# A change to a kernel

A Trainium2 kernel in raw Bass. Each change is traced through the code before it is run; then its result is given, and at the end why.

## The inputs

From the reference program:

~~~python
D_MODEL = 1024
BATCH = 1
SEQ = 512
DEPTH = 2
CHUNK = 64
Q_BLOCK = 128
D_MIX = D_MODEL
N_GROUPS = 4
GROUP_WIDTH = D_MIX // N_GROUPS
HEAD_DIM = 64
GROUP_HEADS = GROUP_WIDTH // HEAD_DIM
MLA_Q_LORA = D_MODEL // 4
MLA_KV_LORA = D_MODEL // 8
MLA_NOPE = HEAD_DIM
MLA_ROPE = HEAD_DIM // 2
MLA_V = HEAD_DIM
ROPE_BASE = 10000.0
DIFF_QK = HEAD_DIM // 2
IDX_HEADS = 8
IDX_DIM = 32
TOPK_MAX = 256
CONV_WIDTH = 3
NUM_BUCKETS = 32
MAX_DISTANCE = 128
N_BIAS_HEADS = 2 * GROUP_HEADS + GROUP_HEADS
NORM_EPS = 1e-6
NEG = -1e30
IN_COLS = sum(w for _, w in IN_SPLITS)
DEPTH_2 = 1
MIX_WIDTH = D_MODEL
N_HEADS = MIX_WIDTH // HEAD_DIM
N_HEADS_B = N_HEADS // 4
N_HEADS_A = N_HEADS - N_HEADS_B
WIDTH_A = N_HEADS_A * HEAD_DIM
WIDTH_B = N_HEADS_B * HEAD_DIM
DILATED_PATTERNS = ((128, 1), (512, 4), (2048, 16))
DIL_BLOCK = 128
MOBA_BLOCK = 256
MOBA_TOPK = 3
MOBA_QCHUNK = 64
N_MEM = 256
CROSS_HEADS = 4
CROSS_HEAD_DIM = D_MODEL // CROSS_HEADS
REL_BUCKETS = 32
def setup_inputs(seed=0):
    out = dict(first_inputs(seed))
    for name, value in second_inputs(seed + 1).items():
        if name != "x":
            out[name + "_2"] = value
    return out
def setup_inputs(seed=0):
    import zlib
    import numpy as np
    out = dict(_drawn_inputs(seed))
    spreads = {}
    factors = {'mla_qa_g': 8.0,
     'mla_kva_g': 7.48,
     'g_out_b_2': 3.321,
     'g_cross_2': 8.0,
     'g_mem_2': 8.0,
     'g_ffn2_2': 3.751}
    for name, (base, spread) in spreads.items():
        noise = np.random.default_rng([zlib.crc32(name.encode()), seed]).standard_normal(out[name].shape)
        drawn = base * np.exp(spread * noise) if base else spread * noise
        out[name] = __import__('jax').numpy.asarray(drawn.astype(out[name].dtype))
    for name, factor in factors.items():
        out[name] = (out[name] * factor).astype(out[name].dtype)
    return out
~~~

## The kernel

This version passes the check below. Parts that the changes do not touch are left out, as marked.

~~~python
from contextlib import ExitStack
import numpy as np
import concourse.bass as bass
from concourse import mybir
P = 128
S = 512
D = 1024
KC = D // P
NT = S // P
NQB = S // P
DEPTH = 2
CHUNK = 64
# ... lines 13 to 16 left out
HD = 64
EPS = 1e-6
NEG = 1e30
TAKEN = -3e38
RING = 4
SLOT = 8 * P
LAYER_SLOTS = 44
# ... lines 24 to 26 left out
P_NORM, P_QA, P_KVA, P_SUBLN, P_CONV, P_LINIT, P_LCOMP, P_LAM = 0, 8, 10, 11, 12, 18, 19, 20
N_PAR = P_LAM + 4 * 32
# ... lines 29 to 32 left out
N_B1, N_B2 = 12, 16
B2_EARLY = 9
F32 = mybir.dt.float32
F32R = mybir.dt.float32r
# ... lines 37 to 44 stand in the diff
TAKE = ("QI0", "QI1", "KR", "KI", "CQ0", "CQ1", "CKV", "BQ0", "BK0", "VT0", "BQ1", "BK1", "UK", "UV", "VT1", "UQ",
        "GT0", "GT1", "GT2", "GT3", "DB0", "VT2", "DB1", "VT3", "SQ0", "SK0", "SQ1", "SK1", "DC0", "DC1",
        "GT4", "GT5", "DH0", "DH1", "GT6", "GT7") + tuple(f"OUT{c}" for c in range(KC))
FILLERS = ("BQ1", "UK0", "UK1", "UV0", "UV1", "BK1", "VN0", "VT1", "UQ0", "UQ1", "GT0", "UQ2", "UQ3", "GT1", "GT2", "GT3", "VN1",
# ... lines 49 to 56 left out
TAKE_FROM = [STREAM.index(name) for name in TAKE]
# ... lines 58 to 76 left out
GROUP_B = 2
# ... lines 78 to 272 left out
def build(nc, x, wstream, params, gains, tab1, tab2, hot1, hot2, rope, ident_in, mem, lines1, lines2, out):
    ctx = ExitStack()
    with ctx:
# ... lines 276 to 283 left out
        def sem(name):
            return ctx.enter_context(nc.semaphore(name))
        def bank(name):
            return ctx.enter_context(nc.psum_tensor(name, [P, S], F32))
        proj = [bank("proj0"), bank("proj1")]
        score = [bank("score0"), bank("score1")]
        turned = [bank("turned0"), bank("turned1")]
        opsum = [bank("o0"), bank("o1")]
        ring = sb("ring", [P, RING, SLOT])
        wlo = over("wlo", "ring", [P, RING, SLOT])
        whi = sb("whi", [P, 2, SLOT])
        xT = sb("xT", [P, KC, S])
# ... lines 296 to 300 left out
        ident = sb("ident", [P, P])
        filled = sb("filled", [P, P])
        ones = over("ones", "filled", [P, P])
        prob = sb("prob", [P, 4, S])
        sq = prob
        pT = sb("pT", [P, 4, S])
# ... lines 307 to 313 left out
        par = sb("par", [P, N_PAR])
# ... lines 315 to 318 left out
        ms = sb("ms", [P, 16])
# ... lines 320 to 361 left out
        xnat = view(NT, D)
# ... lines 363 to 371 left out
        memhi = over("memhi", "arena", [P, KC, MEM], at[0] + 2 * D)
        memlo = over("memlo", "arena", [P, KC, MEM], at[0] + 2 * D + KC * MEM)
        memnat, memT, memN = view(2, D), view(KC, MEM), view(KC, MEM)
        memsq = memN
        o2sq, o2sqB = memnat[:, :, 0:S], memnat[:, :, S:2 * S]
        ckT2, cv2 = view(KC, MEM), view(2, D)
        qhi2, khi2 = over("qhi2", "arena", [P, 2, S], at[0]), over("khi2", "arena", [P, 2, S], at[0] + 2 * S)
        cqT2 = view(KC, S)
        cq_hi2, ck_hi2 = over("cq_hi2", "arena", [P, KC, S], at2 + 2 * D), over("ck_hi2", "arena", [P, KC, MEM], (N_B2 + 1) * S)
        cq_lo2, ck_lo2 = over("cq_lo2", "arena", [P, KC, S], at[0] - KC * S), over("ck_lo2", "arena", [P, KC, MEM], at2 + 6 * D)
        at[0] = at2
        onat = view(NT, D)
        inner_at = B2_EARLY * S
        assert inner_at + 2 * FC * S <= ARENA
        inner_hi = over("inner_hi", "arena", [P, FC, S], inner_at)
        inner_lo = over("inner_lo", "arena", [P, FC, S], inner_at + FC * S)
        wload = [sem(f"wload{s}") for s in range(RING)]
        hi_ready = sem("hi_ready")
        w0_loaded, w0_hi, w0_lo = sem("w0_loaded"), sem("w0_hi"), sem("w0_lo")
# ... lines 391 to 396 stand in the diff
        bias_done, bias_out = sem("bias_done"), sem("bias_out")
        tab_zero, tab_loaded = sem("tab_zero"), [sem("tab1_loaded"), sem("tab2_loaded")]
        ones_filled, ones_set, line_saved = sem("ones_filled"), sem("ones_set"), sem("line_saved")
# ... lines 400 to 404 left out
        mean_ready, root_ready = sem("mean_ready"), sem("root_ready")
# ... lines 406 to 410 left out
        hh_ready, h_ready = sem("hh_ready"), sem("h_ready")
# ... lines 412 to 431 left out
        idx_bank = (score[0], score[1], opsum[0], opsum[1])
        V_BANK = (opsum[0], turned[0], opsum[0], opsum[1])
        UP_BANK = {"UK0": turned[0], "UK1": turned[1], "UV0": opsum[1], "UV1": opsum[0]}
        def turn_bank(g):
            return turned[0] if g < B_STEPS else turned[g % 2]
        def quad_bank(s, u):
# ... lines 438 to 444 stand in the diff
        min_ready, exp_ready = sem("min_ready"), sem("exp_ready")
        rrow_ready, scaled_ready = sem("rrow_ready"), sem("scaled_ready")
        rrow_step = sem("rrow_step")
# ... lines 448 to 464 left out
        halves_of = (slice(0, S // 2), slice(S // 2, S))
# ... lines 466 to 508 left out
                eng.wait_ge(job_done, MIX_JOB[name] + 1)
        final_bank = [proj[FINAL_JOB % 2], proj[1 - FINAL_JOB % 2], score[0], score[1], opsum[0], opsum[1], turned[1],
                      proj[FINAL_JOB % 2]]
# ... lines 512 to 525 stand in the diff
            sp.dma_start(ropes[HD:HD + 32, :, :], rope).then_inc(rope_loaded, 16)
            def save_lines():
                sp.wait_ge(bias_out, 2)
                for heads, lines in ((slice(0, N_B1), lines1), (slice(N_B1, N_B1 + N_B2), lines2)):
# ... lines 530 to 536 stand in the diff
            def load(n, s):
                src = wstream[n] if isinstance(n, int) else wstream[bass.ds(n, 1)].rearrange("a p n -> p (a n)")
                sp.dma_start(ring[:, s, :], src).then_inc(wload[s], 16)
            for L in range(DEPTH):
                for i in range(LAYER_SLOTS):
                    sp.wait_ge(job_done, layer_job(L, JOBS[SLOT_JOB[i]]) + 1)
                    if i == SLOT_OF["UK"]:
                        sp.wait_ge(up_done, L * 4 + 2)
                    if i == SLOT_OF["UV"]:
                        sp.wait_ge(up_done, L * 4 + 4)
                    to = L * LAYER_SLOTS + i + RING
                    load(to - to % LAYER_SLOTS + TAKE_FROM[to % LAYER_SLOTS] if to < FFN1_AT else to, i % RING)
# ... lines 549 to 552 left out
            def load_v(n):
                u, block = (stream_of(n) - PAIR_AT - 4 * KC) % 2, stream_of(n) // 2 * 2
                assert (PAIR_AT + 4 * KC) % 2 == 0
                src = bass.AP(wstream.tensor, block * P * SLOT + u * 4 * P, [[SLOT, P], [P * SLOT, 2], [1, 4 * P]])
                sp.dma_start(ring[:, n % RING, :].rearrange("p (b n) -> p b n", b=2), src).then_inc(wload[n % RING], 16)
# ... lines 558 to 565 left out
            def load_ffn(n0, j0):
                with sp.Fori(0, FC // 2) as i:
                    for s in range(4):
                        sp.wait_ge(job_done, i * 4 + (j0 + s + 1))
                        load(i * 4 + (stream_of(n0) + s + RING), s)
                load2(n0 + 2 * FC, n0 + FFN_SLOTS)
            def load_bias2(heads):
                for h in heads:
                    sp.dma_start(bias2[:, h, :], bass.AP(lines2.tensor, h * FW, [[1, P], [1, S]])).then_inc(bias2_loaded, 16)
            load_bias2(range(B2_EARLY))
            load_ffn(FFN1_AT, FFN1_JOB)
            sp.wait_ge(job_done, FFN1_JOB + FFN_JOBS)
            load_bias2(range(B2_EARLY, N_B2))
            sp.dma_start(memnat, mem.rearrange("(t p) d -> p t d", p=P)).then_inc(mem_loaded, 16)
            load2(PAIR_AT, FFN2_AT)
            load_ffn(FFN2_AT, FFN2_JOB)
            for n in range(8):
                t, half = n // 2, n % 2
                sp.wait_ge(onat_ready[half], t + 1)
                sp.dma_start(out[t * P:(t + 1) * P, half * S:(half + 1) * S], onat[:, t, half * S:(half + 1) * S])\
                    .then_inc(out_saved, 16)
            sp.wait_ge(out_saved, 16 * 8)
        @block.gpsimd
        def _(pool):
            pool.memset(filled[:, :], 1.0).then_inc(ones_filled, 1)
            pool.wait_ge(ones_filled, 1)
            pool.tensor_copy(rounded(ones[:, :]), filled[:, :]).then_inc(ones_set, 1)
            pool.memset(halves[:, :], 0.0).then_inc(ones_set, 1)
            pool.memset(mhalf[:, :], -0.5).then_inc(ones_set, 1)
            pool.memset(tabbuf[:, :], 0.0).then_inc(tab_zero, 1)
            pool.wait_ge(tab_zero, 1)
            pool.wait_ge(ones_set, 3)
            pool.memset(halves[0:HD, 0:1], 1.0).then_inc(ones_set, 1)
            pool.memset(halves[HD:P, 1:2], 1.0).then_inc(ones_set, 1)
            def root(n):
                pool.tensor_tensor(ms[:, 0:n], ms[:, 0:n], mhalf[:, 0:n], ALU.pow).then_inc(root_ready, 1)
            def low_half(s, h, half):
                cols = slice(half * SLOT // 2, (half + 1) * SLOT // 2)
# ... lines 604 to 608 left out
            def norm_root(count):
                pool.wait_ge(mean_ready, count + 1)
                root(NT)
            def add_square(ready, count, c):
# ... lines 613 to 615 left out
                pool.tensor_tensor(sq[:, 3, :], sq[:, 0, :] if c == 1 else sq[:, 3, :], sq_last if c == KC - 1 else sq[:, c % 3, :],
                                   ALU.add).then_inc(sq_added, 1)
# ... lines 618 to 620 left out
            pool.wait_ge(ones_set, 5)
            for half, loaded in enumerate((w0_loaded, wload[0])):
                pool.wait_ge(loaded, 16)
                for q in (2 * half, 2 * half + 1):
                    cols = slice(q * SLOT // 4, (q + 1) * SLOT // 4)
                    pool.tensor_copy(rounded(whi[:, 0, cols]), ring[:, 0, cols]).then_inc(w0_hi if q < 3 else hi_ready, 1)
                cols = slice(half * SLOT // 2, (half + 1) * SLOT // 2)
# ... lines 628 to 643 left out
            def layer(L):
# ... lines 645 to 662 left out
                pool.tensor_tensor(sq[:, 0, :], sq[:, 0, :], sq[:, 1, :], ALU.add).then_inc(latsq_added, 1)
                prepare_after("CKV")
                prepare_after("BQ0")
                pool.wait_ge(mean_ready, L * 2 + 2)
# ... lines 667 to 674 left out
                for h in range(4):
                    pool.tensor_tensor(kA[rows, h, :], krope[rows, 0, :], krope[rows, 1, :], ALU.add).then_inc(kA_ready, 1)
                pool.wait_ge(kA_ready, L * 4 + 4)
                def q_rope(h, part, low):
# ... lines 679 to 686 left out
                    else:
                        pool.tensor_tensor(qA[rows, h, :], qA[rows, h, :], swq[rows, h, :], ALU.add).then_inc(qA_ready, 1)
# ... lines 689 to 700 left out
                def c_bias(a):
# ... lines 702 to 708 left out
                    pool.tensor_tensor(cbias[:, n % 4, 0:width(qb)], index[:, qb - 1, 0:width(qb)],
                                       rising(bias1[:, 8 + 2 * pair + h, :], width(qb)), ALU.add).then_inc(cbias_ready, 1)
# ... lines 711 to 725 left out
            def add_both(L):
                for c in range(1, KC):
# ... lines 728 to 733 left out
                    pool.tensor_tensor(sqg[0], sqg[0], sqg_of(c), ALU.add).then_inc(sqg_added, 1)
# ... lines 735 to 740 left out
            pool.wait_ge(mean_ready, SPREAD_NO[R_FIRST] + 1)
# ... lines 742 to 752 left out
            for s in range(MIX_FILLED):
                p = (s - 6) // 4 if s >= 6 and s % 4 == 2 else 0
                if p == GROUP_B - 1:
                    pool.wait_ge(o2sq_ready, GROUP_B)
                    pool.tensor_tensor(o2sqB[:, 0, :], o2sqB[:, 0, :], o2sqB[:, 1, :], ALU.add).then_inc(o2B_added, 1)
                if p > GROUP_B:
# ... lines 759 to 761 left out
                    pool.tensor_tensor(o2sq[:, 0, :], o2sq[:, 0, :], o2sq[:, 1, :], ALU.add).then_inc(o2sq_added, 1)
                for name in MIX_ENDED[s]:
                    mix_low(name)
                    if name in ("MT1", "MT2", "MT3"):
# ... lines 766 to 769 left out
                        pool.tensor_tensor(memsq[:, 0:2, :], memsq[:, 0:2, :], memsq[:, 2 * n:2 * n + 2, :], ALU.add)\
# ... lines 771 to 774 left out
            pool.wait_ge(mean_ready, SPREAD_NO[R_HEADS] + 1)
# ... lines 776 to 781 left out
            norm_root(len(SPREAD_NO) + 2 * DEPTH)
        @block.tensor
        def _(pe):
            pe.wait_ge(ones_set, 1)
# ... lines 786 to 797 stand in the diff
                n = w.shape[1]
                for t in range(blocks):
                    mm = pe.matmul(to[:, col + n * t:col + n * (t + 1)], chunk[:, t * P:(t + 1) * P], w,
                                   start=(first and t == 0), stop=False, skip_group_check=True)
                return mm
            def norm_sum(n):
                pe.wait_ge(sq_added, (n - 1) * (KC - 1) + (KC - 1))
                add_squares(turned[0], 0, sq[:, 3, :], True).then_inc(sum_done, 1)
            def spread_roots(to, factors, rows=P, row0=0, blocks=NT):
                for t in range(blocks):
                    mm = pe.matmul(to[row0:row0 + rows, t * P:(t + 1) * P], ones[:, 0:rows], factors[:, t, :],
                                   start=True, stop=True)
                return mm
            def spread_parts(to, parts):
                for p in range(2):
                    mm = pe.matmul(to[:, :], rounded(ones[:, :]), rounded(parts[:, p, :]), start=(p == 0), stop=(p == 1))
                return mm
            def norm_spread(r):
                pe.wait_ge(spread_ready, r + 1)
                spread_parts(turned[1], factors[0]).then_inc(spread_done, 1)
            def products(b, s, h, blocks, hi, lo, rhs, first=True, last=True, there=None):
                for n, k in enumerate(blocks):
                    if there is not None:
                        there(k)
                    cols = slice(k % 8 * P, (k % 8 + 1) * P)
                    for p, (w, v) in enumerate(((whi[:, h, cols], hi), (whi[:, h, cols], lo), (wlo[:, s, cols], hi))):
                        mm = pe.matmul(b, rounded(w), rounded(rhs(v, k)), start=(first and n == 0 and p == 0),
                                       stop=(last and n == len(blocks) - 1 and p == 2))
                return mm
# ... lines 827 to 833 stand in the diff
                        cols = slice(k * P, (k + 1) * P)
                        if k < 6:
                            pe.wait_ge(w0_hi, k // 2 + 1)
                        else:
# ... lines 838 to 845 stand in the diff
                            pe.wait_ge(w0_lo, 1)
                        else:
                            pe.wait_ge(lo_ready, 1)
                        mm = pe.matmul(b, rounded(wlo[:, 0, k * P:(k + 1) * P]), rounded(hhi[:, k, :]), start=False,
                                       stop=(n == KC + LOW_LAG - 1))
                mm.then_inc(job_done, 1)
                pe.wait_ge(x1_out, 1)
            def second_job(b):
# ... lines 854 to 860 stand in the diff
                            pe.matmul(b, rounded(whi[:, 1, k * P:(k + 1) * P]), rounded(v[:, k, :]), start=(k == 0 and p == 0),
                                      stop=False)
                    if k == LOW_LAG1:
                        pe.wait_ge(lo_ready, 2)
# ... lines 865 to 875 left out
            for L in range(DEPTH):
# ... lines 877 to 883 left out
                def h_there(k):
                    if k == SUM_CHUNK:
                        norm_sum(L)
                    pe.wait_ge(h_ready, L * KC + (k + 1))
# ... lines 888 to 901 left out
                def raw_slot(name):
                    i = SLOT_OF[name]
                    pe.wait_ge(wload[i % RING], L * (16 * LAYER_SLOTS // RING) + 16 * (i // RING + 1))
# ... lines 905 to 936 left out
                if L == 0:
                    pe.wait_ge(xt_out, 2)
                    pe.wait_ge(xt_out2, 4)
# ... lines 940 to 956 left out
                for n, name in enumerate(IDX_JOBS):
                    for k in range(KC):
# ... lines 959 to 961 left out
                        if (n, k) in LATENT_AT:
# ... lines 963 to 965 left out
                            else:
                                pe.wait_ge(latsq_ready, L * 3 + 3)
                                add_squares(turned[0], NT, sq[:, 2, :]).then_inc(latsum_done, 1)
                for k in range(KC):
                    in_chunk("VT0", k)
                    if k == 2:
                        pe.wait_ge(spread_ready, L * LAYER_ROOTS + (R_LATENT + 1))
                        spread_parts(turned[1], factors[0])
                        spread_parts(turned[0], factors[1]).then_inc(spread_done, 1)
# ... lines 975 to 984 left out
                def up_v(half):
                    w, b = raw_slot("UV"), UP_BANK[f"UV{half}"]
                    for t in range(2):
                        tok = (2 * half + t) * P
# ... lines 989 to 1206 left out
            def kv_chunk(name, k):
# ... lines 1208 to 1215 left out
                if n < KC:
                    cols = slice(k * P, (k + 1) * P)
# ... lines 1218 to 1220 left out
                else:
                    u, t = n % 2, k // 4
                    kk, tok = 4 * u + k % 4, slice(t * P, (t + 1) * P)
# ... lines 1224 to 1344 left out
            for k in range(KC):
# ... lines 1346 to 1352 left out
                if k == 5:
                    pe.wait_ge(o2sq_ready, KC)
                    add_squares(turned[0], 0, sq[:, 0, :]).then_inc(o2sum_done, 1)
# ... lines 1356 to 1372 left out
            spread_parts(turned[0], factors[0]).then_inc(heads_spread, 1)
            late_lows(MIX_JOB["OUT1"], MIXOUT_AT + 1, 3)
            pe.wait_ge(spread_ready, R_HEADS + 1)
            spread_parts(turned[1], factors[1]).then_inc(spread_done, 1)
# ... lines 1377 to 1437 left out
            add_squares(turned[0], 0, sq[:, 3, :], True)
            pe.wait_ge(last_squared, 1)
            add_squares(turned[0], 0, sq_last[:, halves_of[0]], blocks=NT // 2)
            pe.wait_ge(sq_ready, (N_FINAL - 1) * KC + KC)
            add_squares(turned[0], NT // 2, sq_last[:, halves_of[1]], blocks=NT // 2).then_inc(sum_done, 1)
            for n in range(8):
# ... lines 1444 to 1448 left out
                for c in range(4):
                    if t == 0:
                        pe.wait_ge(xg_ready, 4 * half + c + 1)
                    mm = pe.transpose(final_bank[n][:, c * P:(c + 1) * P], yT[:, 4 * half + c, t * P:(t + 1) * P], ident[:, :])
# ... lines 1453 to 1470 stand in the diff
                act.activation(sq[:, c % 3, :] if c < KC - 1 else sq_last, xT[:, c, :], ACT.Square).then_inc(sq_ready, 1)
            def high(src, dst, ready, scale=1.0):
                act.activation(rounded(dst), src, ACT.Copy, scale=scale).then_inc(ready, 1)
            def make_high(s, h, half=None):
                if half is None:
                    high(ring[:, s, :], whi[:, h, :], hi_ready)
                elif half == 0:
                    act.activation(rounded(whi[:, h, 0:SLOT // 2]), ring[:, s, 0:SLOT // 2], ACT.Copy)
                else:
                    high(ring[:, s, SLOT // 2:SLOT], whi[:, h, SLOT // 2:SLOT], hi_ready)
            def make_high2(n, half=None):
                if half != 1:
                    act.wait_ge(wload[n % RING], 16 * (n // RING + 1))
                    slot_used(act, half_before(n))
                make_high(n % RING, half_of(n), half)
            def high_h(c, gain_ap):
                high(xT[:, c, :], hhi[:, c, :], hh_ready, gain_ap)
            def copy_R(spreads):
                act.wait_ge(spread_done, spreads)
                act.activation(R[:, :], turned[1][:, :], ACT.Copy).then_inc(R_ready, 1)
            def softmax_exp(n, i, W, total=None):
                act.wait_ge(min_ready, n)
                act.activation(prob[:, i, 0:W], prob[:, i, 0:W], ACT.Exp, bias=negmax[:, i:i + 1], scale=-1.0,
                               accum_out=rowsum[:, i:i + 1] if total is None else total).then_inc(exp_ready, 1)
            def copy_turned(g, W, turns, pvs, b):
# ... lines 1496 to 1503 stand in the diff
                    act.wait_ge(x0_out, 1)
# ... lines 1505 to 1516 stand in the diff
                act.activation(sqg_of(c), xT[:, c, :], ACT.Square, scale=gain[:, G_FIRST + c:G_FIRST + c + 1])\
                    .then_inc(sqg_ready, 1)
            act.wait_ge(gain_loaded, 16)
            for L in range(DEPTH):
                def take(name):
                    act.wait_ge(job_done, layer_job(L, name) + 1)
                    return proj[bank_of(L, name)]
                def prepare_after(name):
                    for i in PREP.get(name, ()):
                        act.wait_ge(wload[i % RING], L * (16 * LAYER_SLOTS // RING) + 16 * (i // RING + 1))
                        act.wait_ge(job_done, layer_job(L, JOBS[SLOT_JOB[half_before(i)]]) + 1)
                        if i == SLOT_OF["KR"]:
                            at = SLOT_OF["KI"]
                            act.wait_ge(wload[at], L * (16 * LAYER_SLOTS // RING) + 16)
                            act.activation(ring[:, i, :].rearrange("p (k n) -> p k n", n=P)[:, :, 32:64],
                                           ring[:, at, :].rearrange("p (k n) -> p k n", n=P)[:, :, 0:32], ACT.Copy)\
                                .then_inc(kw_ready, 1)
                            act.wait_ge(kw_ready, L + 1)
                        make_high(i % RING, half_of(i))
                if L > 0:
                    act.wait_ge(wload[1], L * (16 * LAYER_SLOTS // RING) + 16)
                    act.wait_ge(job_done, layer_job(L, "QI0"))
# ... lines 1539 to 1545 stand in the diff
                copy_R(L * 2 + 1)
                for n, name in enumerate(("QI0", "QI1")):
                    if L > 0 or n == 1:
                        prepare_after(name)
                    wait_out(act, L, name)
                    high(qidxT[:, n, :], idx_hi[:, n, :], idx_hi_ready)
                if L == 0:
                    for half in range(2):
                        act.wait_ge(bias_done, half + 1)
                        act.activation(linebuf[0:N_B1 + N_B2, half * (FW // 2):(half + 1) * (FW // 2)],
                                       bias_bank[half][0:N_B1 + N_B2, 0:FW // 2], ACT.Copy, scale=-1.0).then_inc(bias_out, 1)
                prepare_after("KR")
                act.wait_ge(kidx_out, L + 1)
                for r in (0, 64, 96):
                    act.activation(kidxT[r:r + 32, :], kidxT[32:64, :], ACT.Copy).then_inc(kidx_moved, 1)
# ... lines 1561 to 1563 left out
                act.activation(krope[HD:HD + 32, 1, :], krope[HD + 32:P, 1, :], ACT.Copy).then_inc(krope_moved, 1)
                act.wait_ge(wi_turned, L + 1)
                act.activation(widx[:, :, :].rearrange("p t h -> p (t h)"), opsum[0][:, 0:8 * NT], ACT.Copy).then_inc(wi_copied, 1)
                prepare_after("CQ0")
                def square_latent(n):
                    wait_out(act, L, LATENTS[n])
                    act.activation(sq[:, n, :], cqn[:, n, :] if n < 2 else ckvn, ACT.Square).then_inc(latsq_ready, 1)
# ... lines 1571 to 1595 left out
                def copy_up_q(h):
# ... lines 1597 to 1599 left out
                    act.activation(swq[HD:HD + 32, h, :], src[96:P, :], ACT.Copy, scale=-(96 ** -0.5)).then_inc(job_free[bank_of(L, name)], 1)
                def copy_up_k(pair):
                    act.wait_ge(up_done, L * 4 + (pair + 1))
                    act.activation(kA[0:HD, 2 * pair, :], UP_BANK[f"UK{pair}"][0:HD, :], ACT.Copy)
                    act.activation(kA[0:HD, 2 * pair + 1, :], UP_BANK[f"UK{pair}"][HD:P, :], ACT.Copy).then_inc(up_out, 1)
# ... lines 1605 to 1643 left out
                for s in range(LAST_STEP):
                    if 2 <= s < FILL_STEPS:
                        for g in step_groups(s - 2):
# ... lines 1647 to 1650 left out
                            act.activation(pT[:, g % 4, 0:W], turn_bank(g)[:, 0:W], ACT.Copy).then_inc(turn_out, 1)
# ... lines 1652 to 1671 left out
                    if s == SQUARE_STEP:
                        for pair in range(2):
                            act.wait_ge(o_free[pair], L * 3 + 1)
                            act.activation(oBsq[:, pair, :], oB[:, pair, :], ACT.Square).then_inc(oBsq_ready, 1)
# ... lines 1676 to 1683 left out
                act.dma_start(par[:, :], params[L + 1]).then_inc(par_loaded, 16)
# ... lines 1685 to 1696 left out
            act.wait_ge(wload[1], 16 * (FFN1_AT // RING + 1))
            act.wait_ge(job_done, FFN1_JOB)
            make_high(1, 1)
            def ffn(j0, n0, f, norm):
                def up_jobs(i, first=False):
                    for s in range(2):
# ... lines 1703 to 1711 left out
                        act.activation(rounded(inner_hi[:, bass.ds(i * 2 + s, 1), :].rearrange("p a n -> p (a n)")
                                               if not isinstance(i, int) else inner_hi[:, 2 * i + s, :]),
                                       tmp[:, s, :], ACT.Copy).then_inc(inner_split, 1)
                def prepare_up(i, s):
                    act.wait_ge(wload[(s + 2) % RING], i * 16 + 16 * ((n0 + s + 2) // RING + 1))
# ... lines 1717 to 1721 left out
                for t in range(3 * KC):
# ... lines 1723 to 1725 left out
                    if t % 3 == 2 and norm == N_FINAL and t // 3 == KC - 1:
                        act.wait_ge(last_out, 1)
                        act.activation(sq_last[:, halves_of[0]], xT[:, KC - 1, halves_of[0]], ACT.Square).then_inc(last_squared, 1)
# ... lines 1729 to 1748 left out
            def after_mix(name):
# ... lines 1750 to 1769 left out
                elif what == "MT":
# ... lines 1771 to 1781 left out
                    act.activation(memsq[:, 2 * n:2 * n + 2, :], memT[:, 2 * n:2 * n + 2, :], ACT.Square).then_inc(memsq_ready, 1)
                elif what == "VN":
# ... lines 1784 to 1787 left out
                    act.activation(v2[:, n % 2, :], opsum[n % 2][:, :], ACT.Copy).then_inc(v_copied, 1)
            for name in MIX_ORDER[:3]:
                after_mix(name)
            def square_heads(p):
# ... lines 1792 to 1794 left out
                to = o2sqB[:, p, :] if p < GROUP_B else sq[:, 0, :] if p == KC - 1 else o2sq[:, min(p - GROUP_B, 1), :]
                act.activation(to, yT[:, PAIR_ORDER[p], :], ACT.Square).then_inc(o2sq_ready, 1)
# ... lines 1797 to 1875 left out
            for t in range(NT):
                act.wait_ge(final_turned, 2 * t + 1)
                act.activation(onat[:, t, 0:S], final_bank[2 * t][:, :], ACT.Copy, scale=ms[:, t:t + 1]).then_inc(onat_ready[0], 1)
            act.wait_ge(par_loaded, 16 * (DEPTH + 1))
        @block.vector
        def _(dve):
            def make_low(s, h, count):
                dve.wait_ge(hi_ready, count)
                dve.tensor_tensor(rounded(wlo[:, s, :]), ring[:, s, :], whi[:, h, :], ALU.subtract).then_inc(lo_ready, 1)
            def make_low2(n):
                make_low(n % RING, half_of(n), split_no(n) + 1)
            def low_h(h8, c, gain_ap):
                dve.wait_ge(hh_ready, h8 + (c + 1))
                dve.scalar_tensor_tensor(rounded(hlo[:, c, :]), xT[:, c, :], gain_ap, hhi[:, c, :], ALU.mult, ALU.subtract)\
                    .then_inc(h_ready, 1)
# ... lines 1891 to 1906 left out
            def split_factors(r, n):
                dve.wait_ge(root_ready, r + 1)
                dve.tensor_copy(rounded(ms[:, 2 * NT:2 * NT + n]), ms[:, 0:n]).then_inc(split_step, 1)
                dve.wait_ge(split_step, 2 * SPLIT_AT.index(r) + 1)
                dve.tensor_tensor(ms[:, 0:n], ms[:, 0:n], ms[:, 2 * NT:2 * NT + n], ALU.subtract).then_inc(split_step, 1)
# ... lines 1912 to 1923 left out
            def norm(n, r, second):
                second()
                dve.wait_ge(sum_done, n)
                mean_squares(turned[0], ((0, 0, NT, D),)).then_inc(mean_ready, 1)
# ... lines 1928 to 1932 left out
            def row_min(i, W, src, bias):
                dve.tensor_tensor_reduce(prob[:, i, 0:W], src[:, 0:W], bias, 1.0, 3e38, ALU.add, ALU.min,
                                         negmax[:, i:i + 1]).then_inc(min_ready, 1)
            def residual(j_done, j, c, scale):
                dve.wait_ge(job_done, j_done)
                dve.scalar_tensor_tensor(xT[:, c, :], proj[j % 2][:, :], scale, xT[:, c, :], ALU.mult, ALU.add)\
# ... lines 1939 to 1943 left out
            def copy_x(c):
                return dve.tensor_copy(xT[:, c, :], x_bank[c][:, :])
            dve.wait_ge(xt_done, 1)
            copy_x(0).then_inc(x0_out, 1)
            dve.wait_ge(x0_out, 1)
            for n, c in enumerate(X_ORDER):
                dve.wait_ge(hh_ready, n + 1)
# ... lines 1951 to 1960 stand in the diff
                .then_inc(gain2_ready, 1)
            for L in range(DEPTH):
                def prepare_after(name):
# ... lines 1964 to 1966 left out
                def take(name):
                    dve.wait_ge(job_done, layer_job(L, name) + 1)
                    return proj[bank_of(L, name)]
# ... lines 1970 to 1973 left out
                for i in range(2):
                    a = P_LAM + 64 * i
                    dve.tensor_tensor_reduce(lamtmp[:, 32 * i:32 * i + 32],
                                             par[:, a:a + 32], par[:, a + 32:a + 64], 1.0, 0.0,
                                             ALU.mult, ALU.add, lam[:, i:i + 1]).then_inc(lam_step, 1)
# ... lines 1979 to 2012 left out
                for i, name in enumerate(IDX_JOBS):
                    for n in IDX_OF[i]:
# ... lines 2015 to 2020 left out
                        else:
                            dve.wait_ge(idx_added, L * IDX_UNITS + (n - 2))
                            dve.scalar_tensor_tensor(index[:, qb - 1, 0:W], relu[:, n % 4, 0:W], w, index[:, qb - 1, 0:W],
                                                     ALU.mult, ALU.add).then_inc(idx_added, 1)
                    if not IDX_OF[i]:
# ... lines 2026 to 2030 left out
                        mean_squares(turned[0], ((0, 0, NT, 256), (NT, NT, NT, 128))).then_inc(mean_ready, 1)
# ... lines 2032 to 2037 left out
                dve.tensor_tensor(lam[:, 6:7], par[:, P_SUBLN:P_SUBLN + 1], par[:, P_LCOMP:P_LCOMP + 1], ALU.mult).then_inc(lam_ready, 1)
                dve.wait_ge(lam_ready, L * 3 + 2)
                dve.tensor_tensor(lam[:, 5:6], lam[:, 4:5], par[:, P_LINIT:P_LINIT + 1], ALU.subtract).then_inc(lam_ready, 1)
# ... lines 2041 to 2074 left out
                def row_scales(s):
# ... lines 2076 to 2078 left out
                    if s < B_STEPS:
# ... lines 2080 to 2084 left out
                        dve.scalar_tensor_tensor(prob[:, i, 0:W], prob[:, i + 1, 0:W], r, prob[:, i, 0:W],
                                                 ALU.mult, ALU.add).then_inc(scaled_ready, 2)
# ... lines 2087 to 2089 left out
                    for b in range(2):
                        dve.tensor_scalar(prob[:, i + b, 0:W], prob[:, i + b, 0:W], rrow[:, i + b:i + b + 1], None, ALU.mult,
                                          ALU.add, accum_out=lamtmp[:, b:b + 1]).then_inc(scaled_ready, 1)
                def o_out(o):
                    branch, pair = "BAC"[o // 2], o % 2
                    dve.wait_ge(pv_done, L * LAYER_GR + 8 * (o + 1))
                    if branch == "B":
                        if pair == 0:
                            dve.wait_ge(kA_ready, L * 4 + 4)
                        dve.tensor_copy(oB[:, pair, :], opsum[pair][:, :]).then_inc(o_free[pair], 1)
                    else:
                        c = pair + 4 * (branch == "C")
                        dve.wait_ge(gate_ready, L * 8 + (c + 1))
                        dve.tensor_tensor(yT[:, c, :], opsum[pair][:, :], yT[:, c, :], ALU.mult).then_inc(o_free[pair], 1)
# ... lines 2104 to 2111 left out
                def conv(i, part):
# ... lines 2113 to 2118 left out
                    if part == 1:
                        dve.wait_ge(conv_step, s0 + 1)
                        dve.tensor_scalar(dC[:, i, :], dU[:, i, :], w[2], None, ALU.mult).then_inc(conv_step, 1)
                        for late in (1, 2):
                            dve.wait_ge(conv_step, s0 + (1 + late))
                            dve.scalar_tensor_tensor(dC[:, i, late:S], dU[:, i, 0:S - late], w[2 - late], dC[:, i, late:S],
                                                     ALU.mult, ALU.add).then_inc(conv_step, 1)
                        dve.wait_ge(conv_step, s0 + 4)
                        dve.tensor_tensor(dC[:, i, :], dC[:, i, :], dB[:, i, :], ALU.mult).then_inc(conv_step, 1)
                def subln_mean():
                    dve.scalar_tensor_tensor(beps, bsum, EPS, bsum, ALU.mult, ALU.mult).then_inc(beps_ready, 1)
# ... lines 2130 to 2468 left out
def _layer_slots(w_in, w_uq, w_ukv, w_out):
# ... lines 2470 to 2478 left out
    cols = [p["c_qidx"]] + [p["c_kidx"]] * 4 + [_pad(p["c_widx"], HD), kr, swap]
# ... lines 2480 to 2506 left out
def kernel(**inputs):
# ... lines 2508 to 2523 left out
    params = np.zeros((DEPTH + 1, P, N_PAR), np.float32)
    for l in range(DEPTH):
# ... lines 2526 to 2529 left out
        params[l, :, P_SUBLN] = np.tile(a["diff_subln_g"][l], 2)
# ... lines 2531 to 2559 left out
~~~

## The check

Each version is built for the chip and then run in the instruction-level simulator with its race detector on. The run must end, and the outputs must be finite and agree with the reference within bounds. A version can fail by a data race, a semaphore race, a deadlock, NaN or inf, wrong values, a read of memory that it has not written, or a refusal by the build. The simulator fills memory that was never written with NaN and refuses most reads of bytes that still belong to an earlier tile.

## Change 1, to the kernel above

~~~diff
--- before.py
+++ after.py
@@ -37,8 +37,10 @@
 ALU = mybir.AluOpType
 ACT = mybir.ActivationFunctionType
 PRE_JOBS = 0
-WARM = 12
-X_ORDER = (1, 2, 3, 4, 5, 6, 7, 0)
+WARM = 6
+X_ORDER = (1, 2, 3, 0, 4, 5, 6, 7)
+TURNS_AFTER = 1
+X_PIECES = ((0, 1, 2, 3), (4, 5, 6, 7))
 STREAM = ("QI0", "QI1", "KI", "KR", "CQ0", "CQ1", "CKV", "BQ0", "BQ1", "BK0", "BK1", "SQ0", "SQ1", "SK0", "SK1",
           "VT0", "VT1", "VT2", "VT3", "GT0", "GT1", "GT2", "GT3", "UQ", "UK", "UV", "GT4", "GT5", "GT6", "GT7",
           "DB0", "DB1", "DC0", "DC1", "DH0", "DH1") + tuple(f"OUT{c}" for c in range(KC))
@@ -391,6 +393,7 @@
         lo_ready, pool_lo_ready = sem("lo_ready"), sem("pool_lo_ready")
         part_done = sem("part_done")
         x_loaded = [sem(f"x_loaded{t}") for t in range(NT)]
+        table_loaded, sq_split = sem("table_loaded"), sem("sq_split")
         ident_loaded, gain_loaded, par_loaded = sem("ident_loaded"), sem("gain_loaded"), sem("par_loaded")
         xsq_ready, xt_done, xt_out, xt_out2 = sem("xsq_ready"), sem("xt_done"), sem("xt_out"), sem("xt_out2")
         x0_out, x1_out, rope_loaded = sem("x0_out"), sem("x1_out"), sem("rope_loaded")
@@ -438,7 +441,7 @@
             return (score[0], score[1], turned[1], opsum[quad_out(s)])[u]
         def score_bank(s, b):
             return quad_bank(s - 1, 2 + b) if 2 <= s < B_STEPS and s % 2 else score[b]
-        x_bank = (proj[0], proj[1], turned[0], turned[1], score[0], score[1], opsum[0], opsum[1])
+        x_bank = (turned[0], proj[1], score[0], score[1], opsum[0], opsum[1], turned[1], turned[0])
         bias_bank = score
         four_banks = (score[0], score[1], turned[0], turned[1])
         score_done = sem("score_done")
@@ -512,14 +515,20 @@
         block = ctx.enter_context(nc.Block())
         @block.sync
         def _(sp):
-            sp.dma_start(par[:, :], params[0]).then_inc(par_loaded, 16)
-            sp.wait_ge(x_loaded[2], 16)
+            sp.dma_start(ident[:, :], ident_in).then_inc(ident_loaded, 16)
+            for i, chunks in enumerate(X_PIECES):
+                cols = slice(chunks[0] * P, (chunks[-1] + 1) * P)
+                for t in range(NT):
+                    sp.dma_start(xnat[:, t, cols], x[t * P:(t + 1) * P, cols]).then_inc(x_loaded[t], 16)
+                if i in (0, len(X_PIECES) - 1):
+                    cols = slice(0, SLOT // 2) if i == 0 else slice(SLOT // 2, SLOT)
+                    sp.dma_start(ring[:, 0, cols], wstream[TAKE_FROM[0]][:, cols]).then_inc(w0_loaded if i == 0 else wload[0], 16)
+            sp.dma_start(ring[:, 1, :], wstream[TAKE_FROM[1]]).then_inc(wload[1], 16)
             sp.wait_ge(tab_zero, 1)
             for n, (tab, hot, heads) in enumerate(((tab1, hot1, slice(0, N_B1)), (tab2, hot2, slice(N_B1, N_B1 + N_B2)))):
                 sp.dma_start(tabbuf[34 * n:34 * n + 34, heads], tab).then_inc(tab_loaded[n], 16)
                 sp.dma_start(hotbuf[34 * n:34 * n + 32, :], hot[0:32, :]).then_inc(tab_loaded[n], 16)
                 sp.dma_start(hotbuf[34 * n + 32:34 * n + 34, :], hot[32:34, :]).then_inc(tab_loaded[n], 16)
-            sp.dma_start(ring[:, 1, :], wstream[TAKE_FROM[1]]).then_inc(wload[1], 16)
             sp.dma_start(gain[:, :], gains).then_inc(gain_loaded, 16)
             for s in range(2, RING):
                 sp.dma_start(ring[:, s, :], wstream[TAKE_FROM[s]]).then_inc(wload[s], 16)
@@ -530,7 +539,7 @@
                     sp.dma_start(lines, linebuf[heads, :]).then_inc(line_saved, 16)
                 sp.wait_ge(line_saved, 32)
                 sp.wait_ge(xt_done, KC)
-                sp.wait_ge(xsq_ready, 4)
+                sp.wait_ge(xsq_ready, 8)
             def load_bias1(heads):
                 for h in heads:
                     sp.dma_start(bias1[:, h, :], bass.AP(lines1.tensor, h * FW, [[1, P], [1, S]])).then_inc(bias1_loaded, 16)
@@ -786,12 +795,16 @@
             for _ in range(WARM):
                 pe.matmul(turned[0][:, 0:P], ones[:, :], ones[:, :], start=True, stop=True)
             pe.wait_ge(ident_loaded, 16)
-            for tok in range(NT):
-                pe.wait_ge(x_loaded[tok], 16)
-                for c in range(KC):
+            def turn_x(piece, tok):
+                pe.wait_ge(x_loaded[tok], 16 * (piece + 1))
+                for c in X_PIECES[piece]:
+                    if c == KC - 1 and tok == 0:
+                        pe.wait_ge(x0_out, 1)
                     mm = pe.transpose(x_bank[c][:, tok * P:(tok + 1) * P], xnat[:, tok, c * P:(c + 1) * P], ident[:, :])
                     if tok == NT - 1:
                         mm.then_inc(xt_done, 1)
+            for tok in range(NT):
+                turn_x(0, tok)
             pe.wait_ge(ones_set, 5)
             def add_squares(to, col, chunk, first=False, blocks=NT, weights=None):
                 w = ones[:, 0:1] if weights is None else weights
@@ -827,7 +840,7 @@
             def chunk_of(v, k):
                 return v[:, k, :]
             def first_job(b):
-                pe.wait_ge(x0_out, 1)
+                turns = [(piece, tok) for piece in range(1, len(X_PIECES)) for tok in range(NT)]
                 for n in range(KC + LOW_LAG):
                     if n < KC:
                         k = X_ORDER[n]
@@ -838,8 +851,13 @@
                             pe.wait_ge(hi_ready, 1)
                         pe.wait_ge(hh_ready, n + 1)
                         pe.matmul(b, rounded(whi[:, 0, cols]), rounded(hhi[:, k, :]), start=(n == 0), stop=False)
+                        if n == 0:
+                            turn_x(*turns.pop(0))
                         pe.wait_ge(h_ready, n + 1)
                         pe.matmul(b, rounded(whi[:, 0, cols]), rounded(hlo[:, k, :]), start=False, stop=False)
+                    for turn_of in turns[:TURNS_AFTER]:
+                        turn_x(*turn_of)
+                    del turns[:TURNS_AFTER]
                     if n >= LOW_LAG:
                         k = X_ORDER[n - LOW_LAG]
                         if k < KC // 2:
@@ -854,7 +872,7 @@
                 pe.wait_ge(hi_ready, 2)
                 for k in range(KC + LOW_LAG1):
                     if k == KC - 2:
-                        pe.wait_ge(xt_out, 1)
+                        pe.wait_ge(xt_out2, 1)
                         norm_spread(R_NORM)
                     if k < KC:
                         for p, v in enumerate((hhi, hlo)):
@@ -1453,18 +1471,16 @@
                 mm.then_inc(final_turned, 1)
         @block.scalar
         def _(act):
-            for t in range(NT):
-                act.dma_start(xnat[:, t, :], x[t * P:(t + 1) * P, :]).then_inc(x_loaded[t], 16)
-                if t == 0:
-                    act.dma_start(ident[:, :], ident_in).then_inc(ident_loaded, 16)
-            for half, loaded in enumerate((w0_loaded, wload[0])):
-                cols = slice(half * SLOT // 2, (half + 1) * SLOT // 2)
-                act.dma_start(ring[:, 0, cols], wstream[TAKE_FROM[0]][:, cols]).then_inc(loaded, 16)
-            def square_x(tok):
-                act.wait_ge(x_loaded[tok], 16)
-                to = (prob, pT)[tok // 2][:, tok % 2 * 2:tok % 2 * 2 + 2, :].rearrange("p a b -> p (a b)")
-                act.activation(to, xnat[:, tok, :], ACT.Square, accum_out=ms[:, tok:tok + 1]).then_inc(xsq_ready, 1)
-            square_x(0)
+            act.dma_start(par[:, :], params[0]).then_inc(par_loaded, 16)
+            act.wait_ge(ones_set, 1)
+            act.activation(prob[:, 3, 0:P], ones[:, :], ACT.Square).then_inc(table_loaded, 1)
+            def square_x(tok, half):
+                act.wait_ge(x_loaded[tok], 16 if half == 0 else 16 * len(X_PIECES))
+                act.activation((prob, pT)[half][:, tok, :], xnat[:, tok, half * S:(half + 1) * S], ACT.Square,
+                               accum_out=ms[:, NT * half + tok:NT * half + tok + 1]).then_inc(xsq_ready, 1)
+            act.wait_ge(table_loaded, 1)
+            for tok in range(NT - 1):
+                square_x(tok, 0)
             def square(n, c):
                 if 3 <= c < KC - 1:
                     act.wait_ge(sq_added, (n - 1) * (KC - 1) + max(1, c - 3))
@@ -1496,8 +1512,6 @@
                 act.wait_ge(turn_done, turns)
                 act.wait_ge(pv_done, pvs)
                 act.activation(pT[:, g % 4, 0:W], b[:, 0:W], ACT.Copy).then_inc(turn_out, 1)
-            square_x(1)
-            square_x(2)
             act.wait_ge(par_loaded, 16)
             for n, c in enumerate(X_ORDER):
                 if c == 0:
@@ -1505,12 +1519,15 @@
                 else:
                     act.wait_ge(xt_done, c + 1)
                 high(xT[:, 0, :] if c == 0 else x_bank[c][:, :], hhi[:, c, :], hh_ready, par[:, P_NORM + c:P_NORM + c + 1])
+                if c == 0:
+                    act.wait_ge(h_ready, 1)
+                    act.activation(xT[:, 1, :], x_bank[1][:, :], ACT.Copy).then_inc(x1_out, 1)
             act.wait_ge(wload[1], 16)
             act.wait_ge(hi_ready, 1)
             make_high(1, 1)
-            act.wait_ge(h_ready, 1)
-            act.activation(xT[:, 1, :], x_bank[1][:, :], ACT.Copy).then_inc(x1_out, 1)
-            square_x(3)
+            square_x(NT - 1, 0)
+            for tok in range(2):
+                square_x(tok, 1)
             def square_first(L, c):
                 if c >= 4:
                     act.wait_ge(sqg_added, L * (KC - 2) + (c - 3))
@@ -1539,7 +1556,7 @@
                     make_high(1, 1)
                 else:
                     act.wait_ge(h_ready, KC)
-                    for c in range(4, KC):
+                    for c in (6, 4, 5, 7):
                         act.activation(xT[:, c, :], x_bank[c][:, :], ACT.Copy).then_inc(xt_out2, 1)
                 if L == 0:
                     prepare_after("QI0")
@@ -1951,10 +1968,15 @@
                 dve.scalar_tensor_tensor(rounded(hlo[:, c, :]), xT[:, 0, :] if c == 0 else x_bank[c][:, :],
                                          par[:, P_NORM + c:P_NORM + c + 1], hhi[:, c, :],
                                          ALU.mult, ALU.subtract).then_inc(h_ready, 1)
+            for tok in (2, 3):
+                dve.tensor_tensor_reduce(pT[:, tok, :], xnat[:, tok, S:D], xnat[:, tok, S:D], 1.0, 0.0, ALU.mult, ALU.add,
+                                         ms[:, NT + tok:NT + tok + 1]).then_inc(xsq_ready, 1)
+            dve.wait_ge(xsq_ready, 8)
+            dve.tensor_scalar(ms[:, NT:2 * NT], ms[:, NT:2 * NT], 1.0 / D, EPS, ALU.mult, ALU.add).then_inc(sq_split, 1)
+            dve.wait_ge(sq_split, 1)
+            dve.scalar_tensor_tensor(ms[:, 0:NT], ms[:, 0:NT], 1.0 / D, ms[:, NT:2 * NT], ALU.mult, ALU.add).then_inc(mean_ready, 1)
             copy_x(3).then_inc(xt_out, 1)
             copy_x(2).then_inc(xt_out, 1)
-            dve.wait_ge(xsq_ready, 4)
-            dve.tensor_scalar(ms[:, 0:NT], ms[:, 0:NT], 1.0 / D, EPS, ALU.mult, ALU.add).then_inc(mean_ready, 1)
             spread_two(R_NORM, NT, (0,))
             dve.wait_ge(gain_loaded, 16)
             dve.tensor_tensor(gain2[:, :], gain[:, G_FIRST:G_FIRST + KC], gain[:, G_FFN1:G_FFN1 + KC], ALU.mult)\
~~~

### Trace

1. Hunks in order.
- Constants: `WARM` 12→6, new `X_ORDER`, `TURNS_AFTER = 1`, and `X_PIECES` with two pieces of four chunks.
- Semaphores `table_loaded` and `sq_split` are added.
- `x_bank`: chunk 0 moves to turned[0], 2/3 to score, 4/5 to opsum, 6 to turned[1], 7 to turned[0].
- SP issues ident, eight x loads (two per `x_loaded[t]`), both halves of ring slot 0 and slot 1. The par load moves to ACT.
- `save_lines` waits `xsq_ready` 8.
- PE: `turn_x(piece, tok)`. Piece 1 runs inside `first_job`. The wait on `x0_out` moves to chunk 7, and the `second_job` wait becomes `xt_out2`.
- ACT: a dummy Square, half-row squares, x1 copied inside the loop, copies in order 6, 4, 5, 7.
- DVE: two half-row reduces, then a two-step mean over ms[:, 0:8].

2. Does the new bank map let the first jobs start safely? When job 0 starts, only its bank needs to be free of x. No chunk sits in proj[0] now, and proj[1] holds chunk 1. The bank of job 0 comes from left-out lines, but the old waits (`x0_out` before job 0, `x1_out` at its end) fit proj[0] then proj[1]. `x1_out` is now raised inside the ACT loop after `h_ready` 1, when chunk 1 has been read by `high` and by DVE. The retained `pe.wait_ge(x1_out, 1)` protects proj[1].

3. Chunks 0 and 7 share turned[0]. Chunk 0 finishes at tok 3 of piece 0, giving `xt_done` 1, and DVE then copies it and raises `x0_out`. Later readers of chunk 0 use `xT[:, 0, :]`. PE reaches c=7, tok=0 in the n=0 trip and waits `x0_out` 1. The warm-up matmuls are earlier TensorE writes to that bank, and MATMULs complete in program order. This reuse is ordered.

4. Can PE and ACT block each other?
- Piece 0 raises `xt_done` to 4. ACT's first four chunks are 1, 2, 3, 0, needing counts 2, 3, 4 and `x0_out`.
- PE n=0: high product of chunk 1, turn (1,0), low product, turn (1,1). n=1: turn (1,2). n=2: turn (1,3), raising `xt_done` to 8. Those trips need `hh_ready` and `h_ready` only up to 3.
- n=3 uses chunk 0, n=4 chunk 4, n=7 chunk 7. ACT's added `h_ready` 1 needs only DVE's first low part.
No cycle appears here.

5. Is turned[1] empty when `norm_spread(R_NORM)` writes it? It holds chunk 6. ACT waits `h_ready` KC, which ends the DVE reads, then copies chunk 6 first and raises `xt_out2` to 1. `second_job` waits for that. The chain to `spread_ready` goes through the DVE mean and the Pool root, neither needing job 1. Chunks 4, 5, 7 are covered by `pe.wait_ge(xt_out2, 4)`, and 2, 3 by `xt_out` 2, before the rest of L=0. That settles the evacuation.

6. The mean arithmetic. ACT writes ms[:, 0:4] for half 0 and ms[:, 4:6] for half 1; DVE writes ms[:, 6:8]. Increments are 3+1+2+2 = 8, and DVE waits 8. The scaled second half plus EPS is stored, `sq_split` 1 is awaited, then first/D is added. The result equals total/D+EPS. The two reduces read only SBUF and follow the argument form of the lambda reduce.

7. Do those DVE reduces read loaded bytes? DVE has no x wait, but it has passed `hh_ready` 8, which needs `xt_done` 8, which needs PE's waits for 32 on every `x_loaded[t]`. At 32 all increments have arrived, so that chain is sound. `save_lines` waits `xsq_ready` 8 and `xt_done` 8 before xnat is reused, so DVE's reads are included.

8. The dummy Square reads `ones` after `ones_set` 1, written by Pool's copy. It writes prob[:, 3, 0:P], and `table_loaded` orders that before `square_x(3, 0)` rewrites the area. par moves to ACT with `par_loaded` 16 awaited before `high`. The ring slot 0 halves keep separate semaphores, `w0_loaded` and `wload[0]`; with two pieces both branches issue.

9. What does a count of 16 on `x_loaded[t]` prove? SP runs:
- i=0: `sp.dma_start(xnat[:, t, cols], ...).then_inc(x_loaded[t], 16)` for t=0..3, columns 0:512;
- ring half;
- i=1: the same four with columns 512:1024, on the same four semaphores.
SP has no wait between the pieces, so for t=0 both DMAs may be in flight. PE's `turn_x(0, 0)` waits `16 * (0 + 1)` = 16 and reads columns 0:512. ACT's `square_x(0, 0)` waits 16 and reads the same bytes.

10. Could same-queue order save it? The Trainium skill's DMA page states that completion is not FIFO per issuing engine. It also names this case: with two DMAs in flight on one semaphore, a wait for the first multiple can pass before the first has landed, because early completions of the second fill the count. For example, 14 engines of piece 0 plus 2 of piece 1 give 16, with two engines' partitions of columns 0:512 still unwritten. The same holds for t=1..3; the four DMAs between only make it rarer. In the old code each `x_loaded[t]` received one DMA, so 16 was exact.

11. Does another wait close this? `ident_loaded` and `ones_set` say nothing about x. ACT's first squares stand behind `table_loaded` only. Nothing holds SP back until piece 0 has landed, so the wait for 16 can be met by different increments. The waits for 32 are exact and do not repair the earlier reads.

12. Weighing. Bank reuse, counts, mean arithmetic and progress all close on printed lines. What remains is `x_loaded[t]` at 16 with two unordered DMA increments, met at PE's first transpose and ACT's first half square. If the detector takes one queue's DMAs as completing in order, the version would pass; otherwise the fault is reported at the first such wait. The forecast is a semaphore race.

Verdict before the run: it fails with a semaphore race (chance of passing: 37 in 100).

### Result

The version failed with a semaphore race.

~~~text
SemaphoreRace: Activation (I-9004) waits for semaphore $111 x_loaded0 >= 16, which can be met by SP (I-82) (incremented it to 16) and also by SP (I-87) (incremented it to 32): on hardware the wait may pass after either.
~~~

## Trying a fix

Steps 9 and 10 found this fault. On `x_loaded0`, SP's I-82, the first-piece load, reaches 16 and I-87, the second-piece load, reaches 32, with nothing ordering them apart; Activation I-9004 waits for 16. Each piece and token needs its own semaphore, which keeps both loads in flight and also mends `turn_x`.

~~~diff
--- before.py
+++ after.py
@@ -393,5 +393,5 @@
         lo_ready, pool_lo_ready = sem("lo_ready"), sem("pool_lo_ready")
         part_done = sem("part_done")
-        x_loaded = [sem(f"x_loaded{t}") for t in range(NT)]
+        x_loaded = [[sem(f"x_loaded{i}_{t}") for t in range(NT)] for i in range(len(X_PIECES))]
         table_loaded, sq_split = sem("table_loaded"), sem("sq_split")
         ident_loaded, gain_loaded, par_loaded = sem("ident_loaded"), sem("gain_loaded"), sem("par_loaded")
@@ -520,5 +520,5 @@
                 cols = slice(chunks[0] * P, (chunks[-1] + 1) * P)
                 for t in range(NT):
-                    sp.dma_start(xnat[:, t, cols], x[t * P:(t + 1) * P, cols]).then_inc(x_loaded[t], 16)
+                    sp.dma_start(xnat[:, t, cols], x[t * P:(t + 1) * P, cols]).then_inc(x_loaded[i][t], 16)
                 if i in (0, len(X_PIECES) - 1):
                     cols = slice(0, SLOT // 2) if i == 0 else slice(SLOT // 2, SLOT)
@@ -797,5 +797,5 @@
             pe.wait_ge(ident_loaded, 16)
             def turn_x(piece, tok):
-                pe.wait_ge(x_loaded[tok], 16 * (piece + 1))
+                pe.wait_ge(x_loaded[piece][tok], 16)
                 for c in X_PIECES[piece]:
                     if c == KC - 1 and tok == 0:
@@ -1476,5 +1476,5 @@
             act.activation(prob[:, 3, 0:P], ones[:, :], ACT.Square).then_inc(table_loaded, 1)
             def square_x(tok, half):
-                act.wait_ge(x_loaded[tok], 16 if half == 0 else 16 * len(X_PIECES))
+                act.wait_ge(x_loaded[half][tok], 16)
                 act.activation((prob, pT)[half][:, tok, :], xnat[:, tok, half * S:(half + 1) * S], ACT.Square,
                                accum_out=ms[:, NT * half + tok:NT * half + tok + 1]).then_inc(xsq_ready, 1)
~~~

Each of the eight semaphores receives one DMA of 16, so every wait for 16 names exactly the load of the columns read. The two pieces match the two halves, and PE still waits for all eight loads before `xt_done` reaches 8, which covers DVE's reads. The risks are four more semaphores against the limit, a left-out use of the old list, and a later fault that the first message hid. The printed bank and count chains make a pass likely. Chance of passing: 77 in 100.

The patched version passed the check.

The run confirms that with eight semaphores, one load on each, the check finds no fault in the version; the patched version was not run on a chip. It cures the fault and adds no order: both pieces may still be in flight together, and nothing of the change is given up except four more semaphores. The `turn_x` wait is mended too, though no run tested that hunk alone. Separate semaphores are not the only cure: SP could instead wait for each first-piece load to land before it issues the second-piece load on the same semaphore, which would give up having both in flight.

## Why change 1 failed

The deciding rule is in the Trainium skill's DMA page: each of up to 16 engines posts its own +1, and completion is not FIFO per issuing engine, so while two DMAs on one semaphore can be in flight together, an intermediate multiple of 16 does not name a DMA. Before the change each of these semaphores received one DMA, which made 16 its full count. On a chip, stale partitions of `xnat` could be transposed and squared (not run).

The trace in hindsight. The forecast was right, and by the true cause; steps 9, 10 and 11 decided it and hold. Step 12's doubt, whether the detector takes one queue's DMAs as completing in order, is settled by the message: it does not. The reading in step 2 that job 0 uses proj[0] was inferred from the old waits and rests on left-out lines. The pass of the patched version agrees with the finding that bank reuse, counts and progress close.

To carry over. When a change splits one DMA into several on the same semaphore, check every wait below the final total: unless the later DMA is ordered after the earlier one has landed, or after the wait itself, an intermediate multiple of 16 does not show which one landed.
